# A change to a kernel

A Trainium2 kernel in raw Bass. Each change is traced through the code before it is run; then its result is given, and at the end why.

## The inputs

From the reference program:

~~~python
D_MODEL = 1024
BATCH = 1
SEQ = 512
DEPTH = 1
DEC_BATCH = 8
DEC_SEQ = 8
PAST_LEN = 512
PAGE_SIZE = 128
NSA_HEADS = 8
NSA_KV_HEADS = 2
NSA_GROUP = NSA_HEADS // NSA_KV_HEADS
HEAD_DIM = 64
CMP_LEN = 32
CMP_STRIDE = 16
CMP_HIDDEN = 4 * HEAD_DIM
SEL_BLOCK = 64
SEL_TOP = 16
WINDOW = 512
WIN_Q_BLOCK = 128
SEL_Q_BLOCK = 64
DN_HEADS = 8
DN_HEAD_DIM = 64
CONV_W = 4
DN_CHUNK = 64
NUM_BUCKETS = 32
MAX_DISTANCE = 128
N_GROUPS = 4
EXPERTS_PER_GROUP = 8
N_EXPERTS = N_GROUPS * EXPERTS_PER_GROUP
TOP_K_IN_GROUP = 2
D_EXPERT = D_MODEL // 4
EPS = 1e-6
NEG_INF = -1e30
F32 = jnp.float32
NSA_Q_DIM = NSA_HEADS * HEAD_DIM
NSA_KV_DIM = NSA_KV_HEADS * HEAD_DIM
DN_DIM = DN_HEADS * DN_HEAD_DIM
DN_CONV_DIM = 3 * DN_DIM
MIX_WIDTH = NSA_Q_DIM + DN_DIM
IN_SPLITS = (NSA_Q_DIM, NSA_KV_DIM, NSA_KV_DIM, NSA_KV_DIM, NSA_KV_DIM, NSA_KV_DIM, NSA_KV_DIM,
             3 * NSA_HEADS, DN_CONV_DIM, DN_HEADS, DN_HEADS, DN_DIM)
IN_DIM = sum(IN_SPLITS)
~~~

The reference program's inputs, by name, type and shape:

~~~text
x_prompt: float32 [1, 512, 1024]
x_sample: float32 [8, 8, 1024]
cache_cmp_k: float32 [1, 40, 128, 2, 64]
cache_cmp_v: float32 [1, 40, 128, 2, 64]
cache_sel_k: float32 [1, 40, 128, 2, 64]
cache_sel_v: float32 [1, 40, 128, 2, 64]
cache_win_k: float32 [1, 8, 512, 2, 64]
cache_win_v: float32 [1, 8, 512, 2, 64]
state_delta: float32 [1, 8, 8, 64, 64]
state_conv: float32 [1, 8, 3, 1536]
page_table: int32 [8, 4]
c_prompt: float32 [1, 1024]
c_sample: float32 [8, 1024]
rel_bias: float32 [32, 8]
w_ada: float32 [1, 1024, 6144]
b_ada: float32 [1, 6144]
norm_mix_g: float32 [1, 1024]
norm_ffn_g: float32 [1, 1024]
w_in: float32 [1, 1024, 3368]
cmp_pos_k: float32 [1, 32, 64]
cmp_w1_k: float32 [1, 2048, 256]
cmp_w2_k: float32 [1, 256, 64]
cmp_pos_v: float32 [1, 32, 64]
cmp_w1_v: float32 [1, 2048, 256]
cmp_w2_v: float32 [1, 256, 64]
conv_w: float32 [1, 4, 1536]
dn_a_log: float32 [1, 8]
dn_dt_bias: float32 [1, 8]
dn_norm_g: float32 [1, 64]
w_out: float32 [1, 1024, 1024]
router_group_w: float32 [1, 1024, 4]
router_group_b: float32 [1, 4]
router_expert_w: float32 [1, 1024, 32]
router_expert_b: float32 [1, 32]
expert_w_gate: float32 [1, 32, 1024, 256]
expert_w_up: float32 [1, 32, 1024, 256]
expert_w_down: float32 [1, 32, 256, 1024]
final_norm_g: float32 [1024]
~~~

## The kernel

This version passes the check below. Parts that the changes do not touch are left out, as marked.

~~~python
from contextlib import ExitStack
import math
import numpy as np
import concourse.bass as bass
from concourse import mybir
F32 = mybir.dt.float32
I32 = mybir.dt.int32
ALU = mybir.AluOpType
ACT = mybir.ActivationFunctionType
AX = mybir.AxisListType.X
P = 128
D = 1024
KD = D // P
SEQ = 512
NB = 8
TS = 8
NTOK = SEQ + NB * TS
TILES = 5
PT = SEQ // P
# ... lines 20 to 22 left out
PAGES = PAST // PAGE
NPOOL = NB * PAGES * 5 // 4
H = 8
KV = 2
G = H // KV
# ... lines 28 to 30 left out
NCMP = (SEQ - CMP_LEN) // CMP_STRIDE + 1
assert NCMP == (LS - CMP_LEN) // CMP_STRIDE + 1
CMP_HIDDEN = 256
BUCKETS = 32
# ... lines 35 to 37 left out
CW = 4
NE = 32
# ... lines 40 to 43 left out
NEG = -1e30
SCALE = HD ** -0.5
IN_DIM = 3368
Q0, KV0, GL0, QKV0, BETA0, GATE0 = 0, 512, 1280, 1304, 2840, 2856
ZA = QKV0 - KV0
ZB = IN_DIM - BETA0
ZW = ZA + ZB
Z_GL, Z_B, Z_A, Z_DG = 768, ZA, ZA + 8, ZA + 16
NSEQ = NB + 1
RB_C = 519
RB_W = 1040
STRIP = 896
VAR = [0] * PT + [1]
ROWS = [P] * PT + [NB * TS]
def bucket_edges():
    half = BUCKETS // 2
    edges, last = [], -1
    for n in range(RB_C + 1):
        b = n if n < half else min(BUCKETS - 1, half + int(math.log(n / half) / math.log(MAXDIST / half) * half + 1e-9))
        if b != last:
            assert b == last + 1
            edges.append(n)
            last = b
    assert len(edges) == BUCKETS
    return edges
class Chain:
    def __init__(self, eng, sem):
        self.eng, self.sem, self.n = eng, sem, 0
    def __call__(self, ins):
        self.n += 1
        ins.then_inc(self.sem, 1)
        self.eng.wait_ge(self.sem, self.n)
class Bufs:
    pass
def spread_rows(eng, m, dst, first, n, done):
    eng.dma_start(dst[:, 0].rearrange("p a d -> p (a d)"), m.mod_dram.ap()[0, first * D:(first + n) * D].partition_broadcast(P)).then_inc(done, 16)
    for b in range(NB):
        eng.dma_start(dst[b * TS:(b + 1) * TS, 1].rearrange("p a d -> p (a d)"),
                      m.mod_dram.ap()[1 + b, first * D:(first + n) * D].partition_broadcast(TS)).then_inc(done, 16)
SPREAD_DMAS = 1 + NB
# ... lines 84 to 96 stand in the diff
    edges = bucket_edges()
    WA = 2 * D
    WB = 4 * D
    HALF = NTOK // 2
    groups = [(KV0, ZA // 2, False), (KV0 + ZA // 2, ZA // 2, False), (BETA0, ZB, False),
              (QKV0, 512, True), (QKV0 + 512, 512, True), (QKV0 + 1024, 512, True), (Q0, 512, True)]
    QG = 6
    slot_dmas = [[], [], []]
    for g in range(len(groups)):
        slot_dmas[g % 3].append(KD * KV if g == QG else 1)
    units = []
    for g, (c, w, chan) in enumerate(groups):
        for i in range(4 if chan else TILES):
            units.append((g, i))
    last_unit = [max(n for n, u in enumerate(units) if u[0] == g) + 1 for g in range(len(groups))]
# ... lines 112 to 120 stand in the diff
            return ctx.enter_context(nc.sbuf_tensor(name, shape, F32))
        wring = tb("wring", [P, 3, KD, ZB])
        hT = tb("hT", [P, KD, NTOK])
        x_last = tb("x_last", [P, D])
        spare = m.raw[:, 1]
        small = tb("small", [P, CONVD])
# ... lines 127 to 129 left out
        cT = tb("cT", [P, KD, NSEQ])
        vecT = tb("vecT", [P, 3 * KD])
        modT = tb("modT", [P, 2, KD, NSEQ])
        ssq = tb("ssq", [P, 3, TILES])
        rbT = tb("rbT", [H, BUCKETS])
        hist = small[0:NB * (CW - 1), :]
        convw = small[32:32 + CW, :]
# ... lines 137 to 148 stand in the diff
        block = ctx.enter_context(nc.Block())
# ... lines 150 to 156 stand in the diff
                else:
                    ch = (g - 3) * 4 + i
                    copy(m.xc[:, ch, CW - 1:CW - 1 + HALF], PS[:, b, 0:HALF])
                    copy(m.xc[:, ch, CW - 1 + HALF:CW - 1 + SEQ], PS[:, b + 1, 0:SEQ - HALF])
                    copy(m.xc[:, ch, CW - 1 + SEQ:].rearrange("p (b j) -> p b j", j=TS + CW - 1)[:, :, CW - 1:],
                         PS[:, b + 1, SEQ - HALF:HALF].rearrange("p (b j) -> p b j", j=TS)).then_inc(done, 1)
            else:
                r = ROWS[i]
                o = (0, ZA // 2, ZA)[g]
                dst = m.z[0:r, i, o:o + w]
                if i == PT:
                    copy(dst[:, 0:w // 2], PS[0:r, b, 0:w // 2])
                    copy(dst[:, w // 2:], PS[r:2 * r, b, 0:w // 2]).then_inc(done, 1)
                    return
                src = PS[0:r, b, 0:w] if w <= 512 else PS[0:r, b:b + 2, 0:w // 2]
# ... lines 172 to 186 stand in the diff
                    sp.wait_ge(z_ps, last_unit[g - 3])
                if g == QG:
                    for k in range(KD):
                        for v in range(KV):
                            sp.dma_start(wring[:, g % 3, k, 0:512].rearrange("p (g v d) -> p g v d", v=KV, g=G)[:, :, v],
                                         wv[:, k, v * G * HD:(v + 1) * G * HD].rearrange("p (g d) -> p g d", g=G)).then_inc(w_in[g % 3], 16)
                else:
# ... lines 194 to 211 stand in the diff
                sp.dma_start(gain2[strip(j), :], t["norm_ffn_g"][0, j * 512:(j + 1) * 512].partition_broadcast(NSEQ)).then_inc(bb_in, 16)
            rest(0)
            rest(1)
            weights(3)
            rest(2)
            rest(3)
            weights(4)
            rest(4)
            rest(5)
            weights(5)
            rest(6)
            rest(7)
            weights(6)
            sp.wait_ge(b_ps, KD)
            sp.wait_ge(pt_in, 16)
            load_pages(nc, sp, 0, NB // 2, m, t["cache_cmp_v"], raw[1], m.raw_in[1])
            sp.wait_ge(b_ok, 6)
            for j in range(4):
                sp.dma_start(m.mod_dram.ap()[:, WA:].rearrange("s (q j n) -> j s q n", j=4, n=512)[j], rowsB[strip(j)]).then_inc(b_out, 16)
# ... lines 231 to 233 left out
        def _(pool):
            link = Chain(pool, pchain)
            link(nc.gpsimd.memset(m.ident[:], 0.0))
            nc.gpsimd.affine_select(out=m.ident[:], in_=m.ident[:], compare_op=ALU.not_equal, fill=1.0, base=0,
                                    pattern=[[-1, P]], channel_multiplier=1).then_inc(ident_ok, 1)
# ... lines 239 to 258 left out
            for c in range(2):
                link(nc.gpsimd.tensor_copy(m.chunk[:, c, :].rearrange("p (a j) -> p a j", j=HD),
                                           m.same[:, 0, c * HD:(c + 1) * HD].unsqueeze(1).to_broadcast([P, 2, HD])))
# ... lines 262 to 270 left out
                                             pattern=[[2 * w, nb], [0, 2], [0, w]], channel_multiplier=-1))
            for c in range(2):
                r = slice(c * HD, (c + 1) * HD)
                link(nc.gpsimd.tensor_copy(m.levelC[r], level[r, :, r]))
                link(nc.gpsimd.tensor_copy(m.upincC[r], m.upinc[r, :, r]))
# ... lines 276 to 282 stand in the diff
            pool.dma_start(m.rb_rep.ap()[0:P, :], rows[0].partition_broadcast(P)).then_inc(rb_out, 16)
            pool.dma_start(m.rb_rep.ap()[P:P + TS, :], rows[1].partition_broadcast(TS)).then_inc(rb_out, 16)
            pool.wait_ge(b_ps, KD - 1)
            pool.wait_ge(pt_in, 16)
            load_pages(nc, pool, 0, NB, m, t["cache_cmp_k"], raw[0], m.raw_in[0])
            pool.wait_ge(rb_out, 48)
        @block.scalar
        def _(act):
            act.dma_start(crow[0:1, :], t["c_prompt"]).then_inc(c_in, 16)
            act.dma_start(crow[1:NSEQ, :], t["c_sample"]).then_inc(c_in, 16)
            with nc.allow_non_contiguous_dma(reason="256 words, transposed"):
                act.dma_start(rbT[:, :], t["rel_bias"].rearrange("b h -> h b")).then_inc(rb_in, 16)
            act.dma_start(vecs[0:2 * KD, :], t["b_ada"][0, 0:WA].rearrange("(k p) -> k p", p=P)).then_inc(v_in, 16)
# ... lines 296 to 321 stand in the diff
                    evacuate(act, n, nc.scalar.copy, z_a)
                    if n == LAST_A:
                        act.wait_ge(b_ps, KD)
                        act.wait_ge(pt_in, 16)
                        load_pages(nc, act, NB - 2, NB, m, t["cache_cmp_v"], raw[1], m.raw_in[1])
# ... lines 327 to 389 stand in the diff
                    for j in range(4):
                        V.tensor_tensor(rowsB[strip(j)], PS[strip(j), 6:8, :], rowsB[strip(j)], ALU.add).then_inc(b_ok, 1)
                    dve.wait_ge(b_ok, 4)
                    for j in range(2):
                        V.scalar_tensor_tensor(out=rowsB[strip(j), 1, :], in0=rowsB[strip(j), 1, :], scalar=1.0, in1=gain2[strip(j), :],
                                               op0=ALU.add, op1=ALU.mult).then_inc(b_ok, 1)
        @block.tensor
        def _(pe):
            MM = nc.tensor.matmul
# ... lines 399 to 437 stand in the diff
                    pe.wait_ge(hist_ok, 13)
                for q in range(8):
# ... lines 440 to 455 stand in the diff
                        last = MM(PS[:, b + 1, 0:HALF], lhs, hT[:, k, HALF:NTOK], **s)
                    else:
                        r = ROWS[i]
                        lhs = hT[:, k, i * P:i * P + r]
                        if i == PT:
                            MM(PS[0:r, b, 0:w // 2], lhs, wring[:, g % 3, k, 0:w // 2], **s)
                            last = MM(PS[r:2 * r, b, 0:w // 2], lhs, wring[:, g % 3, k, w // 2:w], **s)
                        elif w <= 512:
                            last = MM(PS[0:r, b, 0:w], lhs, wring[:, g % 3, k, 0:w], **s)
                        else:
# ... lines 466 to 479 stand in the diff
NHC = CMP_HIDDEN // P
LP = CMP_LEN // 2
NPAIR = PAST // 2
assert (NCMP - 1) * CMP_STRIDE + CMP_LEN <= PAST
SEL_K, WIN_K = 0, 1
NCOL = NSEQ * NCMP
OCT = CMP_STRIDE // 2
NOCT = NPAIR // OCT
HCOL = NSEQ * NOCT
XS = CW - 1 + SEQ
XW = XS + NB * (TS + CW - 1)
def keep_busy(nc, bank, lhs, rhs, count):
    for _ in range(count):
        nc.tensor.matmul(bank, lhs, rhs, start=True, stop=True)
def load_pages(nc, eng, first, last, m, pool_rows, dst, done):
    with nc.Fori(first, last, engines=[eng.engine]) as b:
        for pg in range(PAGES):
            page = eng.value_load(m.pt[0:1, bass.ds(b * PAGES + pg, 1)], min_val=0, max_val=NPOOL - 1)
            eng.dma_start(dst[:, bass.ds(b * PAGES + pg, 1), :].rearrange("p o n -> p (o n)"),
                          pool_rows[0, bass.ds(page, 1)].rearrange("o p k d -> (o p) (k d)")).then_inc(done, 16)
def load_page_pairs(nc, eng, first, last, m, pools, dsts, done):
    with nc.Fori(first, last, engines=[eng.engine]) as b:
        for pg in range(PAGES):
            page = eng.value_load(m.pt[0:1, bass.ds(b * PAGES + pg, 1)], min_val=0, max_val=NPOOL - 1)
            for pool_rows, dst in zip(pools, dsts):
                eng.dma_start(dst[:, bass.ds(b * PAGES + pg, 1), :].rearrange("p o n -> p (o n)"),
                              pool_rows[0, bass.ds(page, 1)].rearrange("o p k d -> (o p) (k d)")).then_inc(done, 16)
def stage_middle(nc, m, sb, sem, t, outs):
    PS = m.PS
# ... lines 509 to 516 left out
    w_in, p_in, w2_in = [sem(f"c_w_in{s}") for s in range(2)], sem("c_p_in"), sem("c_w2_in")
# ... lines 518 to 523 left out
    nh = NSEQ * (CW - 1)
# ... lines 525 to 529 left out
    with ExitStack() as ctx:
        def tb(name, shape):
            return ctx.enter_context(nc.sbuf_tensor(name, shape, F32))
        acc = tb("acc", [P, 2, XW])
        sq = tb("sq", [P, 2, NPAD])
# ... lines 535 to 560 left out
        def _(sp):
# ... lines 562 to 581 left out
        def _(pool):
# ... lines 583 to 585 left out
            flat = sel.rearrange("p c n -> p (c n)")
# ... lines 587 to 626 left out
        def _(act):
# ... lines 628 to 698 left out
        def _(dve):
# ... lines 700 to 778 left out
        def _(pe):
            MM = nc.tensor.matmul
            def turn_pages(s):
                for n in range(NU):
# ... lines 783 to 788 left out
                    for j in range(4):
                        src = m.z[:, j, s * P:(s + 1) * P] if n == 0 else raw[s][:, (n - 1) * PAGES + j, :]
# ... lines 791 to 800 left out
            def norms(c):
# ... lines 802 to 808 left out
                lhs = selT[:, c // 4, (c % 4) * P:(c % 4 + 1) * P]
# ... lines 810 to 883 left out
def stage_delta(nc, m, sb, sem, t, outs):
    PS = m.PS
    ss_in = sem("ss_in")
    chain, pchain = sem("d_chain"), sem("d_pchain")
    sp_ok, cn_ok, a_ps, b_ps, c_ps = [sem("d_" + x) for x in ("sp_ok", "cn_ok", "a_ps", "b_ps", "c_ps")]
# ... lines 889 to 891 left out
    ws_ps, v_ok, sk_ps, so_ps, s_ok, o_ok, zero_ok = [sem("d_" + x) for x in ("ws_ps", "v_ok", "sk_ps", "so_ps", "s_ok", "o_ok", "zero_ok")]
# ... lines 893 to 914 left out
    bank = lambda i, h: 2 * (i % 2) + h
    half = [slice(0, C), slice(C, P)]
    with ExitStack() as ctx:
        def tb(name, shape):
            return ctx.enter_context(nc.sbuf_tensor(name, shape, F32))
# ... lines 920 to 932 left out
        S, Sd = tb("S", [P, M4, 2, HD]), tb("Sd", [P, M4, HD])
# ... lines 934 to 953 left out
        def _(sp):
# ... lines 955 to 969 left out
        def _(pool):
# ... lines 971 to 1025 left out
        def _(act):
# ... lines 1027 to 1125 left out
        def _(dve):
# ... lines 1127 to 1275 left out
        def _(pe):
# ... lines 1277 to 1328 left out
            def turn(i, l):
                if l:
                    pe.wait_ge(lt_ok, lv(i, l, 1))
                else:
                    pe.wait_ge(y0_ok, i + 1)
                    if i >= 2:
                        pe.wait_ge(lt_ok, lv(i - 2, LAST[i - 2], 1))
                for e in range(2):
                    for x in range(2):
                        last = nc.tensor.transpose(PS[:, bank(i, e), col(x)], Y[:, i % 4, e * HW + x * P:e * HW + (x + 1) * P], m.ident[:, :])
                    last.then_inc(tt_ps, 1)
# ... lines 1340 to 1379 left out
            pair = lambda mm: S[:, mm].rearrange("p e v -> p (e v)")
# ... lines 1381 to 1494 left out
def stage_attention(nc, m, sb, sem, t, outs):
    PS = m.PS
# ... lines 1497 to 1540 left out
    with ExitStack() as ctx:
        def tb(name, shape):
            return ctx.enter_context(nc.sbuf_tensor(name, shape, F32))
        strip = m.late[:, 0:H * STRIP].rearrange("p (h n) -> p h n", h=H)
# ... lines 1545 to 1565 left out
        def _(sp):
# ... lines 1567 to 1595 left out
        def _(pool):
# ... lines 1597 to 1599 left out
            for v in range(KV):
                q = Qs[rows[v], :, v * G * TS:(v + 1) * G * TS].rearrange("p b (g t) -> p b g t", g=G)
                src = m.qT[rows[v], :, SEQ:].rearrange("p g (b t) -> p b g t", t=TS)
# ... lines 1603 to 1606 left out
            for u in range(NU):
# ... lines 1608 to 1611 left out
                of = gateS[:, a, br:br + 1] if kind == "s" else by_head[:, g::G] if kind == "p" else by_head
# ... lines 1613 to 1619 left out
        def _(act):
# ... lines 1621 to 1635 left out
            def take_turned(u):
                kind, br, a, g = units[u]
                for piece in turn_pieces(u):
                    n, x = at(piece), piece[2]
                    b = PS[:, 4 + n % 2, :]
                    act.wait_ge(pt_ps, n + 1)
                    if u >= 2:
                        act.wait_ge(o_ps, u - 1)
                    if kind == "p":
                        k = KV * P * min(2, a + 1 - 2 * x)
                        nc.scalar.copy(pT(u)[:, x * 4 * P:x * 4 * P + k], b[:, 0:k]).then_inc(pt_a, 1)
                    elif kind == "c":
                        nc.scalar.copy(pT(u)[0:NCMP, x * 4 * P:(x + 1) * 4 * P], b[0:NCMP, :]).then_inc(pt_a, 1)
                    elif br == CMP:
                        nc.scalar.copy(pT(u)[0:NCMP, 0:P], b[0:NCMP, 0:P]).then_inc(pt_a, 1)
                    elif x == 0:
                        nc.scalar.copy(pT(u)[:, 0:4 * P], b).then_inc(pt_a, 1)
                    else:
                        nc.scalar.copy(pT(u)[0:TS, 4 * P:5 * P], b[0:TS, 0:P]).then_inc(pt_a, 1)
# ... lines 1655 to 1674 left out
        def _(dve):
# ... lines 1676 to 1694 left out
            def scores(u):
# ... lines 1696 to 1700 left out
                dst = prob(u)
                c = SEQ - P - a * P
                cmp_keys = lambda base: slice(base + CMP_LEN - 1, base + CMP_LEN + CMP_STRIDE * (NCMP - 1), CMP_STRIDE)
                if kind == "p":
                    if br == SEL and g == 0:
                        dve.wait_ge(strip_in[a if a == 0 else a + 1], 16)
                    src, b, top = PS[:, b0:b0 + 2, 0:w], strip[:, g::G, c:c + w], mx[:, x, 0:KV]
                elif kind == "c":
# ... lines 1709 to 1711 left out
                    src, b, top = PS[:, b0:b0 + 2, 0:G * NCMP].rearrange("p v (g n) -> p v g n", g=G), four(strip[:, :, cmp_keys(c)]), mx[:, x, :]
                else:
                    if u == key_units[0] - 1:
                        dve.wait_ge(bias_in, 16 * 4 * H)
                    src = PS[:, b0:b0 + 2, :].rearrange("p b n -> p (b n)")[:, 0:w]
# ... lines 1717 to 1769 left out
        def _(pe):
# ... lines 1771 to 1774 left out
            def keys(s):
                for piece in key_pieces(s):
# ... lines 1777 to 1786 left out
                    else:
                        for j in range(4):
                            src = m.z[:, j, zc:zc + P] if kind == "kp" else m.pages[:, (SEL_K, WIN_K)[br - 1], (2 * units[u][2] + r) * PAGES + j, :]
# ... lines 1790 to 1821 left out
            def turn(u):
                kind, br, a, g = units[u]
                pe.wait_ge(n_ok, u + 1)
                for piece in turn_pieces(u):
                    n, x = at(piece), piece[2]
                    free(n)
                    bank = PS[:, 4 + n % 2, :]
                    if kind == "p":
                        for j in range(2 * x, min(2 * x + 2, a + 1)):
                            for v in range(KV):
                                q = 2 * (j - 2 * x) + v
                                last = nc.tensor.transpose(bank[:, q * P:(q + 1) * P], prob(u)[:, v, j * P:(j + 1) * P], m.ident[:, :])
                    elif kind == "c":
                        for h in range(G):
                            last = nc.tensor.transpose(bank[0:NCMP, h * P:(h + 1) * P], prob(u)[:, x * G + h, :], m.ident[:, :])
                    elif br == CMP:
                        last = nc.tensor.transpose(bank[0:NCMP, 0:P], prob(u), m.ident[:, :])
                    elif x == 0:
                        for j in range(4):
                            last = nc.tensor.transpose(bank[:, j * P:(j + 1) * P], prob(u)[:, j * P:(j + 1) * P], m.ident[:, :])
                    else:
                        last = nc.tensor.transpose(bank[0:TS, 0:P], prob(u)[:, PAST:LS], m.ident[:, :])
                    last.then_inc(pt_ps, 1)
# ... lines 1845 to 1890 left out
TOPK = 2
NOV = TOPK * NTOK // (T + 1)
NT = NE + NOV
RING = 6
# ... lines 1895 to 1898 left out
ORDER = [x for e in range(NE) for x in [("over", o) for o in range(NOV) if BEFORE[o] == e] + [("base", e)]]
# ... lines 1900 to 1913 left out
def stage_moe(nc, m, sb, sem, t, outs):
    PS = m.PS
    XR = 3
    x_in = [sem(f"r_x_in{i}") for i in range(TILES)]
# ... lines 1918 to 1925 left out
    diag_ok, f_ps, a_ok, sq, rt, o_ok, out_done = [sem("f_" + x) for x in ("diag_ok", "f_ps", "a_ok", "sq", "rt", "o_ok", "out_done")]
# ... lines 1927 to 1929 left out
    with ExitStack() as ctx:
        def tb(name, shape, dt=F32):
            return ctx.enter_context(nc.sbuf_tensor(name, shape, dt))
# ... lines 1933 to 1938 left out
        hT = m.aux[:, 0:2 * D].rearrange("p (s k n) -> p s k n", s=2, n=P)
# ... lines 1940 to 1942 left out
        diag = m.aux[:, 0:TOPK * TILES * P].rearrange("p (c i n) -> p c i n", c=TOPK, n=P)
# ... lines 1944 to 1947 left out
        fg, junk = end[:, 2 * D:3 * D], end[:, 5 * D:6 * D]
# ... lines 1949 to 1951 left out
        spare = m.mixT[:, :, :].rearrange("p c n -> p (c n)")
# ... lines 1953 to 1959 left out
        ssq = tb("ssq_r", [P, 3, TILES])
# ... lines 1961 to 1966 left out
        down, own, cst, emp = tb("down", [P, NE]), tb("own", [P, NE]), tb("cst", [P, NE]), tb("emp", [P, NE])
# ... lines 1968 to 1982 left out
        def _(sp):
            def load_base(n):
                e, done = ORDER[n][1], bw_in[n % RING]
# ... lines 1986 to 2093 left out
            def turn_rows(j):
                r = ROWS[j]
                pe.wait_ge(h_ok, j + 1)
                if j:
                    pe.wait_ge(hT_ok, j)
                for k in range(KD):
                    last = nc.tensor.transpose(PS[:, 4 + k // 4, (k % 4) * P:(k % 4) * P + r], h2[0:r, j, k * P:(k + 1) * P], m.ident[0:r, 0:r])
                last.then_inc(hT_ps, 1)
# ... lines 2102 to 2130 left out
            def turn(n):
                if n >= 2:
                    pe.wait_ge(t_ok, n - 1)
                pe.wait_ge(r_in[n % XR], 16 * (n // XR + 1))
                for c in range(KD):
                    last = nc.tensor.transpose(PS[:, n % 2, c * T:(c + 1) * T], xr[:, n % XR, c * P:(c + 1) * P], m.ident[R, R])
                last.then_inc(t_ps, 1)
# ... lines 2138 to 2430 left out
def build(nc, ins, outs):
    t = ins
    with ExitStack() as ctx:
        def sb(name, shape, dt=F32):
            return ctx.enter_context(nc.sbuf_tensor(name, shape, dt))
        held = []
        def sem(name):
            held.append(nc.alloc_semaphore(name))
            return held[-1]
# ... lines 2440 to 2445 left out
        m.PS = ctx.enter_context(nc.psum_tensor("PS", [P, 8, 512], F32))
# ... lines 2447 to 2450 left out
        m.ident = sb("ident", [P, P])
        m.ones = sb("ones", [P, P])
        m.before = sb("before", [P, P])
        m.eps = sb("eps", [P, 3])
# ... lines 2455 to 2460 left out
        m.pt = sb("pt", [1, NB * PAGES], I32)
# ... lines 2462 to 2466 left out
        with ExitStack() as att:
            m.z = att.enter_context(nc.sbuf_tensor("z", [P, TILES, ZW], F32))
            m.qT = att.enter_context(nc.sbuf_tensor("qT", [P, G, NTOK], F32))
# ... lines 2470 to 2479 left out
                m.convwT = dn.enter_context(nc.sbuf_tensor("convwT", [P, 12, CW], F32))
                m.xc = dn.enter_context(nc.sbuf_tensor("xc", [P, 12, CW - 1 + SEQ + NB * (TS + CW - 1)], F32))
# ... lines 2482 to 2492 left out
            m.V = att.enter_context(nc.sbuf_tensor("V", [P, 2, NB * PAGES, P], F32))
            m.Vn = att.enter_context(nc.sbuf_tensor("Vn", [TS, 2, NB, P], F32))
            m.biasS = att.enter_context(nc.sbuf_tensor("biasS", [P, 2, LS], F32))
            m.pages = att.enter_context(nc.sbuf_tensor("pages", [P, 2, NB * PAGES, P], F32))
# ... lines 2497 to 2524 left out
~~~

## The check

Each version is built for the chip and then run in the instruction-level simulator with its race detector on. The run must end, and the outputs must be finite and agree with the reference within bounds. A version can fail by a data race, a semaphore race, a deadlock, NaN or inf, wrong values, a read of memory that it has not written, or a refusal by the build. The simulator fills memory that was never written with NaN and refuses most reads of bytes that still belong to an earlier tile.

## Change 1, to the kernel above

~~~diff
--- before.py
+++ after.py
@@ -84,13 +84,14 @@
 def stage_front(nc, m, sb, sem, t, outs):
     PS = m.PS
     c_in, v_in, rb_in = sem("c_in"), sem("v_in"), sem("rb_in")
-    a_in = [sem(f"a_in{k}") for k in range(KD)]
+    a_in = [[sem(f"a_in{c}_{q}") for q in range(KD // 2)] for c in range(2)]
     b_in, bb_in = [sem(f"b_in{k}") for k in range(2)], sem("bb_in")
     ident_ok, const, silu_ok, cT_ps, cT_ok, v_ps, v_ok = sem("ident_ok"), sem("const"), sem("silu_ok"), sem("cT_ps"), sem("cT_ok"), sem("v_ps"), sem("v_ok")
     a_ps, row_v, row_a, modT_ps, modT_ok, b_ps, b_ok, b_out = [sem("m_" + x) for x in ("a_ps", "row_v", "row_a", "modT_ps", "modT_ok", "b_ps", "b_ok", "b_out")]
     rb_ok, rb_out, pchain, masks = sem("rb_ok"), sem("rb_out"), sem("m_pchain"), sem("masks")
-    x_in, sq, rt, rc, xn_ok, xT_ps, hT_a, hT_v = [sem(f"x_in{i}") for i in range(TILES)], sem("sq"), sem("rt"), sem("rc"), sem("xn_ok"), sem("xT_ps"), sem("hT_a"), sem("hT_v")
-    w_in = [sem(f"w_in{i}") for i in range(3)]
+    x_in, sq, rt, rc, dg_ok, xT_ps, hT_a, hT_v = [sem(f"x_in{i}") for i in range(TILES)], sem("sq"), sem("rt"), sem("rc"), sem("dg_ok"), sem("xT_ps"), sem("hT_a"), sem("hT_v")
+    hx_a, hx_v, by_ok = sem("hx_a"), sem("hx_v"), sem("by_ok")
+    w_in, w0_in = [sem(f"w_in{i}") for i in range(3)], sem("w0_in")
     z_ps, z_v, z_a, dch = sem("z_ps"), sem("z_v"), sem("z_a"), sem("p_dch")
     pt_in = sem("pt_in")
     hist_in, hist_ps, hist_ok = sem("hist_in"), sem("hist_ps"), sem("hist_ok")
@@ -112,9 +113,12 @@
     own = ["v" if n % 2 else "a" for n in range(len(units))]
     before = lambda n, e: sum(o == e for o in own[:n + 1])
     LAST_A = max(n for n, u in enumerate(units) if u[0] != QG and own[n] == "a")
-    HIST_AFTER = 1
-    REST_AFTER = [4 + 3 * k for k in range(KD)]
+    bank_of = lambda n: n if n < TILES else 2 * ((n - TILES) % 3)
+    BIAS_AFTER = TILES
+    REST_AFTER = [5, 8, 11, 14, 17, 20, 23, 25]
     ROWS_AFTER = REST_AFTER[-1] + 2
+    KC = KD // 2
+    WC = KC * P
     strip = lambda j: slice(32 * j, 32 * j + NSEQ)
     with ExitStack() as ctx:
         def tb(name, shape):
@@ -137,12 +141,15 @@
         crow = small[64:64 + NSEQ, 0:D]
         vecs = small[96:96 + 3 * KD, 0:P]
         flat = lambda a: a[:, :, :].rearrange("p a b -> p (a b)")
-        junk = flat(hT)[:, 0:D]
-        rowsA = flat(hT)[0:NSEQ, D:D + WA]
         mix = flat(m.mixT)
+        junk = mix[:, 0:D]
+        rowsA = [mix[32:32 + NSEQ, (1 + c) * D:(2 + c) * D] for c in range(2)]
+        diag = flat(m.qT)[:, 0:TILES * P].rearrange("p (i n) -> p i n", n=P)
         rrow = mix[0:H, D:D + 2 * RB_W].rearrange("p (v w) -> p v w", v=2)
         rowsB = mix[:, D + 2 * RB_W:2 * D + 2 * RB_W].rearrange("p (q n) -> p q n", q=2)
-        homes = [flat(m.xc)[:, k * WA:(k + 1) * WA] for k in range(3)] + [flat(m.z)[:, k * WA:(k + 1) * WA] for k in range(3)] + [spare[:, k * WA:(k + 1) * WA] for k in range(2)]
+        pair = lambda a, q: a[:, q * 4 * WC:(q + 1) * 4 * WC].rearrange("p (k w n) -> p k w n", k=2, w=2)
+        homes = [[pair(spare, 0), pair(spare, 1), pair(flat(m.xc), 0), pair(flat(m.xc), 1)],
+                 [pair(flat(m.xc), 2), pair(flat(m.z), 0), pair(flat(m.z), 1), pair(flat(m.z), 2)]]
         slotB = [m.raw[:, 0], spare]
         xt = lambda i: m.raw[:, 0, i * D:(i + 1) * D] if i < PT else x_last[:, :]
         raw = [m.raw[:, s].rearrange("p (j n) -> p j n", n=P) for s in range(2)]
@@ -150,7 +157,7 @@
         def evacuate(eng, n, copy, done):
             g, i = units[n]
             c, w, chan = groups[g]
-            b = 2 * (n % 3)
+            b = bank_of(n)
             if chan:
                 if g == QG:
                     copy(m.qT[:, i, :].rearrange("p (b n) -> p b n", b=2), PS[:, b:b + 2, 0:HALF]).then_inc(done, 1)
@@ -172,15 +179,18 @@
                 if w > 512:
                     dst = dst.rearrange("p (b n) -> p b n", b=2)
                 copy(dst, src).then_inc(done, 1)
-        BANK = [0, 1, 2, 3, 4, 1, 3, 5]
         @block.sync
         def _(sp):
             for i in range(PT):
                 sp.dma_start(xt(i), t["x_prompt"][0, i * P:(i + 1) * P, :]).then_inc(x_in[i], 16)
             sp.dma_start(x_last[0:NB * TS, :], t["x_sample"].rearrange("b j d -> (b j) d")).then_inc(x_in[PT], 16)
-            for k in range(KD):
-                sp.dma_start(homes[k], t["w_ada"][0, k * P:(k + 1) * P, 0:WA]).then_inc(a_in[k], 16)
             wv = t["w_in"][0].rearrange("(k p) n -> p k n", p=P)
+            def first_columns(c):
+                for k in range(KD):
+                    sp.dma_start(homes[c][k // 2][:, k % 2], t["w_ada"][0, k * P:(k + 1) * P, 0:WA].rearrange("p (w n) -> p w n", w=2)[:, :, c * WC:(c + 1) * WC]).then_inc(a_in[c][k // 2], 16)
+            def first_weights(c, done):
+                w = groups[0][1]
+                sp.dma_start(wring[:, 0, c * KC:(c + 1) * KC, 0:w], wv[:, c * KC:(c + 1) * KC, KV0:KV0 + w]).then_inc(done, 16)
             def weights(g):
                 c, w, chan = groups[g]
                 if g >= 3:
@@ -194,18 +204,21 @@
                     sp.dma_start(wring[:, g % 3, :, 0:w], wv[:, :, c:c + w]).then_inc(w_in[g % 3], 16)
             def rest(k):
                 if k == 0:
-                    sp.wait_ge(xT_ps, KD + 1)
+                    sp.wait_ge(xT_ps, TILES)
                 elif k == 1:
                     sp.wait_ge(a_ps, KD)
                 else:
                     sp.wait_ge(b_ps, k - 1)
                 sp.dma_start(slotB[k % 2], t["w_ada"][0, k * P:(k + 1) * P, WA:]).then_inc(b_in[k % 2], 16)
-            sp.dma_start(m.pt[:, :], t["page_table"].rearrange("b p -> (b p)").unsqueeze(0)).then_inc(pt_in, 16)
-            weights(0)
+            first_columns(0)
+            first_weights(0, w0_in)
+            first_columns(1)
+            first_weights(1, w_in[0])
+            sp.dma_start(hist, t["state_conv"][0].rearrange("b j c -> (b j) c")).then_inc(hist_in, 16)
+            sp.dma_start(convw, t["conv_w"][0]).then_inc(hist_in, 16)
             weights(1)
             weights(2)
-            sp.dma_start(hist, t["state_conv"][0].rearrange("b j c -> (b j) c")).then_inc(hist_in, 16)
-            sp.dma_start(convw, t["conv_w"][0]).then_inc(hist_in, 16)
+            sp.dma_start(m.pt[:, :], t["page_table"].rearrange("b p -> (b p)").unsqueeze(0)).then_inc(pt_in, 16)
             for j in range(4):
                 sp.dma_start(rowsB[strip(j)], t["b_ada"][0, WA:].rearrange("(q j n) -> j q n", j=4, n=512)[j].partition_broadcast(NSEQ)).then_inc(bb_in, 16)
             for j in range(2):
@@ -276,7 +289,7 @@
                 link(nc.gpsimd.tensor_copy(m.upnegC[r], upneg[r, :, r]))
                 link(nc.gpsimd.tensor_copy(m.identC[r], m.ident[r, r]))
             pool.wait_ge(rb_ok, 2 * (BUCKETS + 1) + 1)
-            pool.wait_ge(z_ps, 1)
+            pool.wait_ge(z_ps, 2 * TILES)
             pool.dma_start(m.rb_dram.ap().rearrange("v h w -> h v w"), rrow[:, :, :]).then_inc(rb_out, 16)
             pool.wait_ge(rb_out, 16)
             rows = m.rb_dram.ap().rearrange("v h w -> v (h w)")
@@ -296,26 +309,31 @@
             act.dma_start(vecs[2 * KD:3 * KD, :], t["norm_mix_g"][0].rearrange("(k p) -> k p", p=P)).then_inc(v_in, 16)
             act.wait_ge(c_in, 32)
             nc.scalar.activation(crow, crow, ACT.Silu).then_inc(silu_ok, 1)
-            act.wait_ge(dch, 1)
-            for i in range(TILES):
+            act.wait_ge(const, 1)
+            def root_mean(i):
                 r = ROWS[i]
                 act.wait_ge(x_in[i], 16)
                 nc.scalar.activation(junk[0:r, :], xt(i)[0:r], ACT.Square, accum_out=ssq[0:r, 0, i:i + 1]).then_inc(sq, 1)
                 act.wait_ge(sq, i + 1)
-            act.wait_ge(const, 1)
-            nc.scalar.activation(ssq[:, 1, :], ssq[:, 0, :], ACT.Sqrt, scale=1.0 / D, bias=m.eps[:, 0:1]).then_inc(rt, 1)
-            act.wait_ge(rc, 1)
-            for i in range(TILES):
-                r = ROWS[i]
-                nc.scalar.activation(xt(i)[0:r], xt(i)[0:r], ACT.Copy, scale=ssq[0:r, 2, i:i + 1]).then_inc(xn_ok, 1)
-            act.wait_ge(a_ps, KD)
-            for j in range(2, 4):
-                nc.scalar.copy(rowsA[:, j * 512:(j + 1) * 512], PS[strip(j), 6, :]).then_inc(row_a, 1)
-            act.wait_ge(modT_ok, 2)
-            for k in range(0, KD, 2):
-                act.wait_ge(xT_ps, k + 1 if k < 5 else k + 2)
-                nc.scalar.activation(hT[:, k, 0:SEQ], PS[:, BANK[k], :], ACT.Identity, scale=modT[:, 1, k, 0:1], bias=modT[:, 0, k, 0:1]).then_inc(hT_a, 1)
-            act.wait_ge(dch, 3)
+                nc.scalar.activation(ssq[0:r, 1, i:i + 1], ssq[0:r, 0, i:i + 1], ACT.Sqrt, scale=1.0 / D, bias=m.eps[0:r, 0:1]).then_inc(rt, 1)
+            def take_turned(i):
+                act.wait_ge(xT_ps, i + 1)
+                src = PS[:, 2 * (i % 2) + 1, :] if i < PT else PS[:, 0, KC * NB * TS:]
+                nc.scalar.copy(hT[:, KC:KD, i * P:i * P + ROWS[i]], src.rearrange("p (k n) -> p k n", k=KC)).then_inc(hx_a, 1)
+            root_mean(0)
+            for i in range(1, TILES):
+                root_mean(i)
+                take_turned(i - 1)
+            take_turned(PT)
+            for c in range(2):
+                act.wait_ge(a_ps, (c + 1) * KD)
+                for j in range(2, 4):
+                    nc.scalar.copy(rowsA[c][:, j * 256:(j + 1) * 256], PS[strip(j), 5, c * 256:(c + 1) * 256]).then_inc(row_a, 1)
+                act.wait_ge(modT_ok, 2 * c + 2)
+                act.wait_ge(hx_v, TILES)
+                for k in range(c * KC, (c + 1) * KC, 2):
+                    nc.scalar.activation(hT[:, k, 0:SEQ], hT[:, k, 0:SEQ], ACT.Identity, scale=modT[:, 1, k, 0:1], bias=modT[:, 0, k, 0:1]).then_inc(hT_a, 1)
+            act.wait_ge(dch, 1)
             for n, (g, i) in enumerate(units):
                 if own[n] == "a":
                     act.wait_ge(z_ps, n + 1)
@@ -327,63 +345,78 @@
         @block.vector
         def _(dve):
             V = nc.vector
-            V.memset(ssq[:, 0, :], 1.0).then_inc(dch, 1)
             dve.wait_ge(cT_ps, 1)
-            V.tensor_copy(cT[:, :, :], PS[:, 7, 0:KD * NSEQ].rearrange("p (k s) -> p k s", s=NSEQ)).then_inc(cT_ok, 1)
+            V.tensor_copy(cT[:, :, :], PS[:, 6, 0:KD * NSEQ].rearrange("p (k s) -> p k s", s=NSEQ)).then_inc(cT_ok, 1)
+            dve.wait_ge(ident_ok, 1)
+            def scaled_identity(i):
+                r = ROWS[i]
+                dve.wait_ge(rt, i + 1)
+                V.reciprocal(ssq[0:r, 2, i:i + 1], ssq[0:r, 1, i:i + 1]).then_inc(rc, 1)
+                dve.wait_ge(rc, i + 1)
+                V.tensor_scalar(diag[0:r, i, 0:r], m.ident[0:r, 0:r], ssq[0:r, 2, i:i + 1], None, ALU.mult).then_inc(dg_ok, 1)
+            def take_turned(i):
+                dve.wait_ge(xT_ps, i + 1)
+                src = PS[:, 2 * (i % 2), :] if i < PT else PS[:, 0, 0:KC * NB * TS]
+                V.tensor_copy(hT[:, 0:KC, i * P:i * P + ROWS[i]], src.rearrange("p (k n) -> p k n", k=KC)).then_inc(hx_v, 1)
+            scaled_identity(0)
+            for i in range(1, TILES):
+                scaled_identity(i)
+                take_turned(i - 1)
+            take_turned(PT)
             dve.wait_ge(v_ps, 1)
-            V.tensor_copy(vecT[:, :], PS[:, 4, 0:3 * KD]).then_inc(v_ok, 1)
-            dve.wait_ge(rb_in, 16)
-            bias = Chain(dve, rb_ok)
-            for v in range(2):
-                bias(V.memset(rrow[:, v, :], NEG))
-                for b in range(BUCKETS):
-                    lo = edges[b]
-                    hi = edges[b + 1] if b + 1 < BUCKETS else RB_C + 1
-                    a, z = RB_C - hi + 1, RB_C - lo + 1
-                    V.tensor_copy(rrow[:, v, a:z], rbT[:, b:b + 1].to_broadcast([H, z - a])).then_inc(rb_ok, 1)
-                bias.n += BUCKETS
-                dve.wait_ge(rb_ok, bias.n)
-            bias(V.memset(rrow[:, 1, 0:RB_C - SEQ + 1], NEG))
-            dve.wait_ge(rt, 1)
-            V.reciprocal(ssq[:, 2, :], ssq[:, 1, :]).then_inc(rc, 1)
-            dve.wait_ge(a_ps, KD)
-            for j in range(2):
-                V.tensor_copy(rowsA[:, j * 512:(j + 1) * 512], PS[strip(j), 6, :]).then_inc(row_v, 1)
-            dve.wait_ge(modT_ps, 1)
+            V.tensor_copy(vecT[:, :], PS[:, 6, 256:256 + 3 * KD]).then_inc(v_ok, 1)
             dve.wait_ge(v_ok, 1)
-            both = modT[:, :, :, :].rearrange("p w k s -> p (w k) s")
-            V.tensor_tensor(both, PS[:, 7, 128:128 + 2 * KD * NSEQ].rearrange("p (k s) -> p k s", s=NSEQ),
-                            vecT[:, 0:2 * KD].unsqueeze(2).to_broadcast([P, 2 * KD, NSEQ]), ALU.add).then_inc(modT_ok, 1)
-            dve.wait_ge(modT_ok, 1)
-            V.scalar_tensor_tensor(out=modT[:, 1], in0=modT[:, 1], scalar=1.0, in1=vecT[:, 2 * KD:].unsqueeze(2).to_broadcast([P, KD, NSEQ]),
-                                   op0=ALU.add, op1=ALU.mult).then_inc(modT_ok, 1)
-            dve.wait_ge(modT_ok, 2)
             def prompt(k):
-                dve.wait_ge(xT_ps, k + 1 if k < 5 else k + 2)
-                V.tensor_scalar(hT[:, k, 0:SEQ], PS[:, BANK[k], :], modT[:, 1, k, 0:1], modT[:, 0, k, 0:1], ALU.mult, ALU.add).then_inc(hT_v, 1)
-            prompt(1)
-            prompt(3)
-            dve.wait_ge(xT_ps, 6)
-            by_b = hT[:, :, SEQ:].rearrange("p k (b j) -> p k b j", j=TS)
-            of = lambda w: modT[:, w, :, 1:].unsqueeze(3).to_broadcast([P, KD, NB, TS])
-            V.tensor_tensor(by_b, PS[:, 5, :].rearrange("p (k b j) -> p k b j", k=KD, j=TS), of(1), ALU.mult).then_inc(dch, 1)
-            dve.wait_ge(dch, 2)
-            V.tensor_tensor(by_b, by_b, of(0), ALU.add).then_inc(hT_v, 1)
-            prompt(5)
-            prompt(7)
+                V.tensor_scalar(hT[:, k, 0:SEQ], hT[:, k, 0:SEQ], modT[:, 1, k, 0:1], modT[:, 0, k, 0:1], ALU.mult, ALU.add).then_inc(hT_v, 1)
+            for c in range(2):
+                ks = slice(c * KC, (c + 1) * KC)
+                dve.wait_ge(a_ps, (c + 1) * KD)
+                for j in range(2):
+                    V.tensor_copy(rowsA[c][:, j * 256:(j + 1) * 256], PS[strip(j), 5, c * 256:(c + 1) * 256]).then_inc(row_v, 1)
+                dve.wait_ge(modT_ps, c + 1)
+                V.tensor_tensor(modT[:, :, ks, :], PS[:, 7, c * P:c * P + 2 * KC * NSEQ].rearrange("p (w k s) -> p w k s", w=2, s=NSEQ),
+                                vecT[:, 0:2 * KD].rearrange("p (w k) -> p w k", w=2)[:, :, ks].unsqueeze(3).to_broadcast([P, 2, KC, NSEQ]), ALU.add).then_inc(modT_ok, 1)
+                dve.wait_ge(modT_ok, 2 * c + 1)
+                V.scalar_tensor_tensor(out=modT[:, 1, ks], in0=modT[:, 1, ks], scalar=1.0, in1=vecT[:, 2 * KD:][:, ks].unsqueeze(2).to_broadcast([P, KC, NSEQ]),
+                                       op0=ALU.add, op1=ALU.mult).then_inc(modT_ok, 1)
+                dve.wait_ge(modT_ok, 2 * c + 2)
+                dve.wait_ge(hx_v, TILES)
+                dve.wait_ge(hx_a, TILES)
+                prompt(c * KC + 1)
+                prompt(c * KC + 3)
+                by_b = hT[:, ks, SEQ:].rearrange("p k (b j) -> p k b j", j=TS)
+                of = lambda w: modT[:, w, ks, 1:].unsqueeze(3).to_broadcast([P, KC, NB, TS])
+                V.tensor_tensor(by_b, by_b, of(1), ALU.mult).then_inc(by_ok, 1)
+                dve.wait_ge(by_ok, c + 1)
+                V.tensor_tensor(by_b, by_b, of(0), ALU.add).then_inc(hT_v, 1)
             V.memset(m.z[:, PT, :], 0.0)
             V.memset(m.xc[:, :, 0:CW - 1], 0.0).then_inc(dch, 1)
-            dve.wait_ge(dch, 3)
+            dve.wait_ge(dch, 1)
+            def bias_rows():
+                dve.wait_ge(rb_in, 16)
+                bias = Chain(dve, rb_ok)
+                for v in range(2):
+                    bias(V.memset(rrow[:, v, :], NEG))
+                    for b in range(BUCKETS):
+                        lo = edges[b]
+                        hi = edges[b + 1] if b + 1 < BUCKETS else RB_C + 1
+                        a, z = RB_C - hi + 1, RB_C - lo + 1
+                        V.tensor_copy(rrow[:, v, a:z], rbT[:, b:b + 1].to_broadcast([H, z - a])).then_inc(rb_ok, 1)
+                    bias.n += BUCKETS
+                    dve.wait_ge(rb_ok, bias.n)
+                bias(V.memset(rrow[:, 1, 0:RB_C - SEQ + 1], NEG))
             dve.wait_ge(hist_ps, 1)
             nh = NB * (CW - 1)
             for c in range(12):
                 V.tensor_copy(m.xc[:, c, CW - 1 + SEQ:].rearrange("p (b j) -> p b j", j=TS + CW - 1)[:, :, 0:CW - 1],
                               PS[:, 6, c * nh:(c + 1) * nh].rearrange("p (b j) -> p b j", j=CW - 1)).then_inc(hist_ok, 1)
-            V.tensor_copy(m.convwT[:, :, :], PS[:, 7, 0:12 * CW].rearrange("p (c j) -> p c j", j=CW)).then_inc(hist_ok, 1)
+            V.tensor_copy(m.convwT[:, :, :], PS[:, 7, 256:256 + 12 * CW].rearrange("p (c j) -> p c j", j=CW)).then_inc(hist_ok, 1)
             for n, (g, i) in enumerate(units):
                 if own[n] == "v":
                     dve.wait_ge(z_ps, n + 1)
                     evacuate(dve, n, V.tensor_copy, z_v)
+                if n == BIAS_AFTER:
+                    bias_rows()
                 if n == ROWS_AFTER:
                     dve.wait_ge(bb_in, 96)
                     dve.wait_ge(b_ps, KD)
@@ -399,39 +432,75 @@
             pe.wait_ge(silu_ok, 1)
             pe.wait_ge(ident_ok, 1)
             for k in range(KD):
-                last = nc.tensor.transpose(PS[:, 7, k * NSEQ:(k + 1) * NSEQ], crow[:, k * P:(k + 1) * P], m.ident[64:64 + NSEQ, 64:64 + NSEQ])
+                last = nc.tensor.transpose(PS[:, 6, k * NSEQ:(k + 1) * NSEQ], crow[:, k * P:(k + 1) * P], m.ident[64:64 + NSEQ, 64:64 + NSEQ])
             last.then_inc(cT_ps, 1)
-            pe.wait_ge(v_in, 32)
-            nc.tensor.transpose(PS[:, 4, 0:3 * KD], vecs, m.ident[96:96 + 3 * KD, 96:96 + 3 * KD]).then_inc(v_ps, 1)
+            def turn(i):
+                r = ROWS[i]
+                pe.wait_ge(dg_ok, i + 1)
+                if i >= 2:
+                    pe.wait_ge(hx_a, i - 1)
+                    pe.wait_ge(hx_v, i - 1)
+                for k in range(KD):
+                    dst = PS[:, 2 * (i % 2) + k // KC, k % KC * P:(k % KC + 1) * P] if i < PT else PS[:, 0, k * r:(k + 1) * r]
+                    last = MM(dst, xt(i)[0:r, k * P:(k + 1) * P], diag[0:r, i, 0:r], start=True, stop=True)
+                last.then_inc(xT_ps, 1)
+            def first_rows(c, q):
+                pe.wait_ge(a_in[c][q], 32)
+                for x in range(2):
+                    k = 2 * q + x
+                    for j in range(4):
+                        last = MM(PS[strip(j), 5, c * 256:(c + 1) * 256], cT[:, k, :], homes[c][q][:, x, j // 2, j % 2 * 256:(j % 2 + 1) * 256], start=(k == 0), stop=(k == KD - 1))
+                    last.then_inc(a_ps, 1)
+            def turn_rows(c):
+                pe.wait_ge(row_v, 2 * (c + 1))
+                pe.wait_ge(row_a, 2 * (c + 1))
+                for q in range(2 * KC):
+                    last = nc.tensor.transpose(PS[:, 7, c * P + q * NSEQ:c * P + (q + 1) * NSEQ], rowsA[c][:, q * P:(q + 1) * P], m.ident[32:32 + NSEQ, 32:32 + NSEQ])
+                last.then_inc(modT_ps, 1)
+            def first_products(i, c):
+                r, w = ROWS[i], groups[0][1]
+                for k in range(c * KC, (c + 1) * KC):
+                    s = dict(start=(k == 0), stop=(k == KD - 1))
+                    if i == 0:
+                        pe.wait_ge(*((hT_v, 3 * c + 1 + k % KC // 2) if k % 2 else (hT_a, k // 2 + 1)))
+                    elif i == PT and k == c * KC:
+                        pe.wait_ge(hT_v, 3 * (c + 1))
+                    lhs = hT[:, k, i * P:i * P + r]
+                    if i == PT:
+                        MM(PS[0:r, i, 0:w // 2], lhs, wring[:, 0, k, 0:w // 2], **s)
+                        last = MM(PS[r:2 * r, i, 0:w // 2], lhs, wring[:, 0, k, w // 2:w], **s)
+                    else:
+                        last = MM(PS[0:r, i, 0:w], lhs, wring[:, 0, k, 0:w], **s)
+                if c:
+                    last.then_inc(z_ps, 1)
+            for i in range(TILES):
+                turn(i)
+                if i == 0:
+                    pe.wait_ge(v_in, 32)
+                    nc.tensor.transpose(PS[:, 6, 256:256 + 3 * KD], vecs, m.ident[96:96 + 3 * KD, 96:96 + 3 * KD]).then_inc(v_ps, 1)
             pe.wait_ge(cT_ok, 1)
-            def first_rows(k):
-                pe.wait_ge(a_in[k], 16)
-                for j in range(4):
-                    last = MM(PS[strip(j), 6, :], cT[:, k, :], homes[k][:, j * 512:(j + 1) * 512], start=(k == 0), stop=(k == KD - 1))
-                last.then_inc(a_ps, 1)
-            def turn(k):
-                for i in range(PT):
-                    last = nc.tensor.transpose(PS[:, BANK[k], i * P:(i + 1) * P], xt(i)[:, k * P:(k + 1) * P], m.ident[:, :])
-                last.then_inc(xT_ps, 1)
-            for k in range(5):
-                first_rows(k)
-            pe.wait_ge(xn_ok, TILES)
+            for q in range(KD // 2):
+                first_rows(0, q)
+            turn_rows(0)
+            pe.wait_ge(w0_in, 16)
+            pe.wait_ge(hx_a, TILES)
+            pe.wait_ge(hx_v, TILES)
+            for i in range(TILES):
+                first_products(i, 0)
+                if i < KD // 2:
+                    first_rows(1, i)
+            turn_rows(1)
+            nh = NB * (CW - 1)
             pe.wait_ge(v_ok, 1)
-            for k in range(5):
-                turn(k)
-            for k in range(KD):
-                last = nc.tensor.transpose(PS[:, 5, k * NB * TS:(k + 1) * NB * TS], x_last[0:NB * TS, k * P:(k + 1) * P], m.ident[0:NB * TS, 0:NB * TS])
-            last.then_inc(xT_ps, 1)
-            for k in range(5, KD):
-                first_rows(k)
-            pe.wait_ge(row_v, 2)
-            pe.wait_ge(row_a, 2)
-            for q in range(2 * KD):
-                last = nc.tensor.transpose(PS[:, 7, 128 + q * NSEQ:128 + (q + 1) * NSEQ], rowsA[:, q * P:(q + 1) * P], m.ident[0:NSEQ, 0:NSEQ])
-            last.then_inc(modT_ps, 1)
-            for k in range(5, KD):
-                pe.wait_ge(hT_v, k - 4)
-                turn(k)
+            pe.wait_ge(hist_in, 32)
+            for c in range(12):
+                nc.tensor.transpose(PS[:, 6, c * nh:(c + 1) * nh], hist[:, c * P:(c + 1) * P], m.ident[0:nh, 0:nh])
+            for c in range(12):
+                last = nc.tensor.transpose(PS[:, 7, 256 + c * CW:256 + (c + 1) * CW], convw[:, c * P:(c + 1) * P], m.ident[32:32 + CW, 32:32 + CW])
+            last.then_inc(hist_ps, 1)
+            pe.wait_ge(w_in[0], 16)
+            for i in range(TILES):
+                first_products(i, 1)
             def rest_rows(k):
                 pe.wait_ge(b_in[k % 2], 16 * (k // 2 + 1))
                 if k == 0:
@@ -440,16 +509,16 @@
                     last = MM(PS[strip(q % 4), 6 + q // 4, :], cT[:, k, :], slotB[k % 2][:, q * 512:(q + 1) * 512], start=(k == 0), stop=(k == KD - 1))
                 last.then_inc(b_ps, 1)
             for n, (g, i) in enumerate(units):
+                if n < TILES:
+                    continue
                 c, w, chan = groups[g]
-                b = 2 * (n % 3)
+                b = bank_of(n)
                 if i == 0:
                     pe.wait_ge(w_in[g % 3], 16 * sum(slot_dmas[g % 3][:g // 3 + 1]))
-                if n >= 3:
-                    pe.wait_ge(z_v if own[n - 3] == "v" else z_a, before(n - 3, own[n - 3]))
+                for x in ((0, 1), (2, 3), (4,))[n - TILES] if n < TILES + 3 else (n - 3,):
+                    pe.wait_ge(z_v if own[x] == "v" else z_a, before(x, own[x]))
                 for k in range(KD):
                     s = dict(start=(k == 0), stop=(k == KD - 1))
-                    if n == 0:
-                        pe.wait_ge(*((hT_v, (0, 1, 0, 2, 0, 4, 0, 5)[k]) if k % 2 else (hT_a, k // 2 + 1)))
                     if chan:
                         lhs = wring[:, g % 3, k, i * P:(i + 1) * P]
                         MM(PS[:, b, 0:HALF], lhs, hT[:, k, 0:HALF], **s)
@@ -466,14 +535,6 @@
                             MM(PS[0:r, b, 0:w // 2], lhs, wring[:, g % 3, k, 0:w // 2], **s)
                             last = MM(PS[0:r, b + 1, 0:w // 2], lhs, wring[:, g % 3, k, w // 2:w], **s)
                 last.then_inc(z_ps, 1)
-                if n == HIST_AFTER:
-                    nh = NB * (CW - 1)
-                    pe.wait_ge(hist_in, 32)
-                    for c in range(12):
-                        nc.tensor.transpose(PS[:, 6, c * nh:(c + 1) * nh], hist[:, c * P:(c + 1) * P], m.ident[0:nh, 0:nh])
-                    for c in range(12):
-                        last = nc.tensor.transpose(PS[:, 7, c * CW:(c + 1) * CW], convw[:, c * P:(c + 1) * P], m.ident[32:32 + CW, 32:32 + CW])
-                    last.then_inc(hist_ps, 1)
                 if n in REST_AFTER:
                     rest_rows(REST_AFTER.index(n))
 NPAD = TILES * P
~~~

### Trace

1. Hunks in order.
- Semaphores: `a_in` becomes 2x4; `dg_ok`, `hx_a`, `hx_v`, `by_ok`, `w0_in` are new; `xn_ok` goes.
- Constants: `bank_of`, `BIAS_AFTER`=5, `REST_AFTER` ending at 25, `KC`=4, `WC`=512; `HIST_AFTER` goes.
- Views: `junk` and `rowsA` move from hT into `mix`; `diag` sits on qT; `homes` is split by column half.
- SP: load order, two-part first weights, `rest(0)` on `xT_ps` 5.
- Pool: waits `z_ps` 10.
- ACT: per-tile root mean, half of the turned copies, in-place modulation.
- DVE: diagonal scaling, other half of the copies, two modulation rounds, bias rows later.
- PE: cT and vecs in bank 6, rows in bank 5, modT in bank 7, group 0 in banks 0 to 4, hist and convw earlier.

2. Do the `mix` views collide? `junk` is columns 0:1024. `rowsA` is partitions 32..40, columns 1024:3072. `rrow` is partitions 0..7, columns 1024:3104. `rowsB` is columns 3104:4128. All are disjoint by partition or column. Whether another scratch sits in the first 1024 columns or on qT lies in left-out lines.

3. `homes`: each pair is 2048 columns. spare takes 4096, xc 6144 of 12*603=7236, z 6144 of 5*1320=6600. `rest(0)` overwrites `raw[:,0]` after `xT_ps` 5, when all five turns have read x; each turn follows `dg_ok`, hence `rt` and `sq`, so the Square reads are done too. `rest(1)` overwrites spare after `a_ps` 8, when all `homes[0]` reads are complete. The memsets of z and xc follow `a_ps` 16 on DVE; ACT's evacuation waits `dch` 1.

4. Counts on loads. Each `a_in[c][q]` gets two DMAs, and PE waits 32. `w0_in` gets 16 and `w_in[0]` gets 16 for the second half; group 3 later waits 32, its load issued after `z_ps` 5, which follows PE's `w_in[0]` wait. Slot 0 still totals 1, 1, 16 DMAs. No count is shared by two loads in flight.

5. Root mean: `ssq` lost its memset, so is an unwritten row read? Each op now takes `0:r`; tile 4 uses 64 rows in Square, Sqrt, reciprocal and diagonal alike. Nothing unwritten is read. The `sq` and `rc` waits order the same-engine reads.

6. Turns: out = x^T times diag, [128, r]. Tile 0 fills banks 0 and 1, tile 1 banks 2 and 3, tile 2 banks 0 and 1 after `hx_a`, `hx_v` 1; tile 4 fills bank 0 after 3, meaning tiles 0 to 2 are out. ACT runs `root_mean(1)` before `take_turned(0)`, and DVE likewise, so PE's `dg_ok` 2 never waits on a later copy. No cycle.

7. Tile 4's evacuation: DVE reads `PS[:, 0, 0:KC * NB * TS]`, columns 0:256, and ACT reads `PS[:, 0, KC * NB * TS:]`, columns 256:512. Both wait only `xT_ps` 5. Same bank, all four quadrants, two engines, no order between them. The Trainium skill's PSUM page says that a VectorE read and a ScalarE read of one bank and quadrant collide even on disjoint columns. This is an open conflict, read against read, which a detector that only pairs writes would skip.

8. Bank 5: `first_rows(0, q)` writes columns 0:256; `turn_rows(0)` waits `row_v` 2 and `row_a` 2 before `first_rows(1, 0)` starts columns 256:512. The new start flag clears bits over the bank but leaves finished data. DVE reads strips 0 and 1 and ACT strips 2 and 3, different quadrants. Column layout: j=0,1 are shift and j=2,3 scale, giving `(w k s)` at `c*128 + q*9`, as the modT read expects.

9. Modulation. The ACT c=1 read of hT k=4,6 was written by ACT itself; ordered? `modT_ok` 4 comes from DVE after its `hx_a` 5 wait, so yes. `hT_v`: three per round; PE waits 1, 2, then 3 for tile 4, and 4, 5, 6 in round two. `hT_a` waits are 1, 2, 3, 4. All match.

10. Group 0 keeps accumulations open in banks 0 to 4 between halves, while PE only starts groups in banks 5, 6 and 7. Tile 4 uses quadrants 0-1 and 2-3 of bank 4 separately. The bits survive, and the sums continue correctly.

11. Bank 6: the vecs transpose goes in after cT; turn 0's `dg_ok` follows the cT copy in DVE's FIFO. Hist overwrites vecs' columns after `v_ok` 1. Closed.

12. Bank 7: `turn_rows(1)` writes columns 128:200 and raises `modT_ps` to 2. DVE then runs `V.tensor_tensor(modT[:, :, ks, :], PS[:, 7, c * P:c * P + 2 * KC * NSEQ]` on all partitions. PE's next lines are `pe.wait_ge(v_ok, 1)`, `pe.wait_ge(hist_in, 32)`, twelve transposes to bank 6, then twelve to `PS[:, 7, 256 + c * CW:256 + (c + 1) * CW]`. Does anything hold those until DVE's round-two read has ended? `v_ok` was raised before the rounds and `hist_in` comes from DMA. The first wait implying that read is `hT_v` 4 or `hT_a` 3 in `first_products(0, 1)`, after the convw writes. So a TensorE write and a VectorE read of bank 7 in the same quadrants are unordered, though the bytes differ (128:200 against 256:304). The removed placement, `if n == HIST_AFTER:`, put these writes after unit 0 had waited on hT, so it carried the missing order. By the skill's PSUM page this pair collides whatever the columns, and it is to be guarded by bank.

13. Round one of modT in bank 7 is safe: PE waits `hT_v` 1 in `first_products(0, 0)` before `turn_rows(1)`.

14. Main loop: unit 5 (banks 0,1) waits units 0,1; unit 6 waits 2,3; unit 7 waits 4, and bank 5's row reads ended before `turn_rows(1)`. From unit 8 the wait is n-3. `rest_rows(0)` after unit 5 waits `hist_ok` 13. There are 31 units; `LAST_A`=26 and `ROWS_AFTER`=27 both follow the last `rest_rows` at 25. SP's `rest(7)` needs `b_ps` 6, from unit 20. Bias rows run after unit 5 on DVE and give `rb_ok` 67; Pool's `z_ps` 10 arrives regardless. No deadlock. The moved `pt` load keeps its `pt_in` waits.

15. Weighing: values, counts and waits appear consistent byte for byte. What remains are the two shared banks of steps 7 and 12. Step 7 is met first and occurs on every schedule if read pairs count; step 12 involves a write with no ordering. The doubt is whether detection works by bank or by byte; by byte, the version would pass. The likelier outcome is a PSUM bank conflict.

Verdict before the run: it fails with a data race (chance of passing: 40 in 100).

### Result

The version failed with a data race.

~~~text
PsumBankConflict: PSUM bank conflict (core 0): Activation READ(PS) and the earlier DVE READ(PS) both use PSUM bank 0, partitions 0-31, and nothing orders them: the earlier instruction is DVE instruction #16 and engine Activation is only synchronized with DVE instructions through #14.
Prior Instruction I-841 : DVE TensorCopy wait:S[xT_ps]>=5 out=[dt.float32@hT_set+512:[[4608, 128], [576, 4], [1, 64]]] in=[dt.float32@PS_set:[[4096, 128], [1, 256]]]  update:S[hx_v]++1
Current Instruction I-624 : ACT TensorCopy wait:S[xT_ps]>=5 out=[dt.float32@hT_set+2816:[[4608, 128], [576, 4], [1, 64]]] in=[dt.float32@PS_set+256:[[4096, 128], [1, 256]]]  update:S[hx_a]++1
~~~

## Trying a fix

Step 7 found this fault: Activation I-624 reads PS+256 and DVE I-841 reads PS+0, both after `xT_ps` 5, in bank 0. A repair must give tile 4's two halves separate banks. Step 12's unordered bank 7 pair is the same kind of slip and needs a wait for `modT_ok` 3.

~~~diff
--- before.py
+++ after.py
@@ -319,5 +319,5 @@
             def take_turned(i):
                 act.wait_ge(xT_ps, i + 1)
-                src = PS[:, 2 * (i % 2) + 1, :] if i < PT else PS[:, 0, KC * NB * TS:]
+                src = PS[:, 2 * (i % 2) + 1, :] if i < PT else PS[:, 1, 0:KC * NB * TS]
                 nc.scalar.copy(hT[:, KC:KD, i * P:i * P + ROWS[i]], src.rearrange("p (k n) -> p k n", k=KC)).then_inc(hx_a, 1)
             root_mean(0)
@@ -442,5 +442,5 @@
                     pe.wait_ge(hx_v, i - 1)
                 for k in range(KD):
-                    dst = PS[:, 2 * (i % 2) + k // KC, k % KC * P:(k % KC + 1) * P] if i < PT else PS[:, 0, k * r:(k + 1) * r]
+                    dst = PS[:, 2 * (i % 2) + k // KC, k % KC * P:(k % KC + 1) * P] if i < PT else PS[:, k // KC, k % KC * r:(k % KC + 1) * r]
                     last = MM(dst, xt(i)[0:r, k * P:(k + 1) * P], diag[0:r, i, 0:r], start=True, stop=True)
                 last.then_inc(xT_ps, 1)
@@ -493,4 +493,5 @@
             nh = NB * (CW - 1)
             pe.wait_ge(v_ok, 1)
+            pe.wait_ge(modT_ok, 3)
             pe.wait_ge(hist_in, 32)
             for c in range(12):
~~~

Tile 4's halves land in columns 0:256 of banks 0 and 1; `hx_a` 3 and `hx_v` 3 already free both from tile 2. `modT_ok` 3 marks the end of the round-two read of bank 7 and needs only `modT_ps` 2, raised before the wait, so no cycle arises. Totals stay unchanged. The remaining risk is scratch reuse of `mix` or `qT` in left-out Pool lines, which the first message may have hidden. Chance of passing: 80 in 100.

The patched version passed the check.

The run confirms that the patched version passes; it was not run on a chip. Separate banks cure the named conflict. No run tested the `modT_ok` 3 hunk alone, so no run shows that it is needed; step 12 argues for it from the code. It also holds back the bank 6 history transposes, which that pair does not require.

"A repair must give" is too strong: a wait between the copies would also do.

## Why change 1 failed

ScalarE and VectorE may not read one PSUM bank in the same quadrants unless one is ordered after the other; disjoint columns do not help. The rule stands in both the message and the Trainium skill's PSUM page, which reports wrong data for colliding readers. A chip would be harmed whenever the two copies overlap in time, which their common wait makes likely (not run). Before the change the turned sample rows lay in bank 5 and DVE alone read them; the bank was reused only after that read.

The trace in hindsight. Step 7 decided it, and the result settles its doubt: read pairs count, and by bank.

Step 14's numbers recount correctly: three groups of 5 and four of 4 give 31 units, and 26 and 27 stand. The last sentence of step 4 is false as written: "No count is shared by two loads in flight", yet two loads raise each `a_in[c][q]`, and two raise `hist_in`. It does no harm, because PE waits for the full 32 in both cases.

Step 12's pair in bank 7 was reported by no run: the failing run stopped at the pair of step 7, and the patched version already had the wait. The code supports the step, since no printed wait before the convw transposes implies DVE's second modT read. Step 2 left the other users of `mix` and qT to unprinted lines; the patched version passed with those views unchanged.

To carry over. When a PSUM evacuation is split between ScalarE and VectorE, check for the short last tile as well that the two halves lie in different banks or quadrants, or that one engine waits for the other; disjoint columns of one bank do not suffice, even for two reads.
